# A change to a kernel

A Trainium2 kernel in Tile for eight cores. Each change is traced through the code before it is run; then its result is given, and at the end why.

## The reference

~~~python
import math
import jax, jax.numpy as jnp
from jax import lax
import numpy as np
D_MODEL = 1024
BATCH = 1
SEQ = 512
DEPTH = 1
MIX_WIDTH = D_MODEL
ATTN_WIDTH = D_MODEL // 2
CONV_WIDTH = MIX_WIDTH - ATTN_WIDTH
HEAD_DIM = 64
N_HEADS = ATTN_WIDTH // HEAD_DIM
ROT_DIM = HEAD_DIM // 4
ROPE_THETA = 500000.0
MOBA_BLOCK = 256
MOBA_TOP_K = 3
Q_CHUNK = 64
CONV_WIDTH_K = 31
D_FF = 4 * D_MODEL
EPS = 1e-6
IN_COLS = 3 * ATTN_WIDTH + 2 * CONV_WIDTH
kernel_name = "hybrid_moba_conformer_parallel_heads"
def rms_norm(x, g):
    xf = x.astype(jnp.float32)
    y = xf * lax.rsqrt(jnp.mean(xf * xf, axis=-1, keepdims=True) + EPS)
    return (y * g.astype(jnp.float32)).astype(x.dtype)
def layer_norm(x, g, b):
    xf = x.astype(jnp.float32)
    mu = jnp.mean(xf, axis=-1, keepdims=True)
    var = jnp.mean(jnp.square(xf - mu), axis=-1, keepdims=True)
    y = (xf - mu) * lax.rsqrt(var + EPS)
    return (y * g.astype(jnp.float32) + b.astype(jnp.float32)).astype(x.dtype)
def rope_tables(seq, dtype):
    half = ROT_DIM // 2
    inv_freq = ROPE_THETA ** (-jnp.arange(half, dtype=jnp.float32) * 2.0 / ROT_DIM)
    ang = jnp.arange(seq, dtype=jnp.float32)[:, None] * inv_freq[None, :]
    return jnp.cos(ang).astype(dtype), jnp.sin(ang).astype(dtype)
def partial_rope(x, cos, sin):
    half = ROT_DIM // 2
    x1 = x[..., :half]
    x2 = x[..., half:ROT_DIM]
    rot = jnp.concatenate([x1 * cos - x2 * sin, x2 * cos + x1 * sin], axis=-1)
    return jnp.concatenate([rot, x[..., ROT_DIM:]], axis=-1)
def moba_attention(q, k, v):
    B, H, S, Dh = q.shape
    s_pad = -(-S // MOBA_BLOCK) * MOBA_BLOCK
    padw = ((0, 0), (0, 0), (0, s_pad - S), (0, 0))
    q = jnp.pad(q, padw)
    k = jnp.pad(k, padw)
    v = jnp.pad(v, padw)
    nb = s_pad // MOBA_BLOCK
    k_blk = k.reshape(B, H, nb, MOBA_BLOCK, Dh)
    v_blk = v.reshape(B, H, nb, MOBA_BLOCK, Dh)
    k_mean = jnp.mean(k_blk.astype(jnp.float32), axis=3)
    gate = jnp.einsum('bhsd,bhnd->bhsn', q.astype(jnp.float32), k_mean)
    q_blk = jnp.arange(s_pad) // MOBA_BLOCK
    past = jnp.arange(nb)[None, :] < q_blk[:, None]
    gate = jnp.where(past[None, None], gate, -jnp.inf)
    n_sel = min(MOBA_TOP_K, max(nb - 1, 1))
    _, sel_idx = lax.top_k(gate, n_sel)
    sel_ok = sel_idx < q_blk[None, None, :, None]
    n_chunks = s_pad // Q_CHUNK
    q_c = jnp.moveaxis(q.reshape(B, H, n_chunks, Q_CHUNK, Dh), 2, 0)
    idx_c = jnp.moveaxis(sel_idx.reshape(B, H, n_chunks, Q_CHUNK, n_sel), 2, 0)
    ok_c = jnp.moveaxis(sel_ok.reshape(B, H, n_chunks, Q_CHUNK, n_sel), 2, 0)
    gather = jax.vmap(jax.vmap(lambda blocks, ix: blocks[ix]))
    scale = HEAD_DIM ** -0.5
    def step(args):
        c, qb, ix, ok = args
        start = c * Q_CHUNK
        own = start // MOBA_BLOCK
        k_own = lax.dynamic_index_in_dim(k_blk, own, axis=2, keepdims=False)
        v_own = lax.dynamic_index_in_dim(v_blk, own, axis=2, keepdims=False)
        qpos = start + jnp.arange(Q_CHUNK)
        kpos = own * MOBA_BLOCK + jnp.arange(MOBA_BLOCK)
        own_logits = jnp.einsum('bhqd,bhkd->bhqk', qb, k_own).astype(jnp.float32) * scale
        own_logits = jnp.where((kpos[None, :] <= qpos[:, None])[None, None], own_logits, -jnp.inf)
        k_sel = gather(k_blk, ix)
        v_sel = gather(v_blk, ix)
        sel_logits = jnp.einsum('bhqd,bhqjtd->bhqjt', qb, k_sel).astype(jnp.float32) * scale
        sel_logits = jnp.where(ok[..., None], sel_logits, -jnp.inf)
        sel_logits = sel_logits.reshape(B, H, Q_CHUNK, n_sel * MOBA_BLOCK)
        probs = jax.nn.softmax(jnp.concatenate([sel_logits, own_logits], axis=-1), axis=-1)
        probs = probs.astype(v.dtype)
        p_sel = probs[..., :n_sel * MOBA_BLOCK].reshape(B, H, Q_CHUNK, n_sel, MOBA_BLOCK)
        p_own = probs[..., n_sel * MOBA_BLOCK:]
        return (jnp.einsum('bhqjt,bhqjtd->bhqd', p_sel, v_sel)
                + jnp.einsum('bhqk,bhkd->bhqd', p_own, v_own))
    out = lax.map(step, (jnp.arange(n_chunks), q_c, idx_c, ok_c))
    out = jnp.moveaxis(out, 0, 2).reshape(B, H, s_pad, Dh)
    return out[:, :, :S]
def conformer_conv(u, b_glu, w_dw, b_dw, g_ln, b_ln):
    u = u + b_glu
    a, gte = jnp.split(u, 2, axis=-1)
    h = a * jax.nn.sigmoid(gte)
    h = lax.conv_general_dilated(h, w_dw, window_strides=(1,),
                                 padding=[(CONV_WIDTH_K - 1, 0)],
                                 dimension_numbers=('NWC', 'WIO', 'NWC'),
                                 feature_group_count=CONV_WIDTH) + b_dw
    h = layer_norm(h, g_ln, b_ln)
    return jax.nn.swish(h)
def setup_float32(seed: int = 0) -> dict:
    key = jax.random.key(0)
    ks = jax.random.split(key, 16)
    f32 = jnp.float32
    L = DEPTH
    nrm = lambda k, shape, fan: jax.random.normal(k, shape, f32) * fan ** -0.5
    return {
        "x": jax.random.normal(ks[0], (BATCH, SEQ, D_MODEL), f32),
        "g_mix_norm": 1.0 + 0.02 * jax.random.normal(ks[1], (L, D_MODEL), f32),
        "w_in": nrm(ks[2], (L, D_MODEL, IN_COLS), D_MODEL),
        "b_glu": 0.02 * jax.random.normal(ks[3], (L, 2 * CONV_WIDTH), f32),
        "w_dw": nrm(ks[4], (L, CONV_WIDTH_K, 1, CONV_WIDTH), CONV_WIDTH_K),
        "b_dw": 0.02 * jax.random.normal(ks[5], (L, CONV_WIDTH), f32),
        "g_conv_ln": 1.0 + 0.02 * jax.random.normal(ks[6], (L, CONV_WIDTH), f32),
        "b_conv_ln": 0.02 * jax.random.normal(ks[7], (L, CONV_WIDTH), f32),
        "w_out": nrm(ks[8], (L, MIX_WIDTH, D_MODEL), MIX_WIDTH),
        "g_mlp_norm": 1.0 + 0.02 * jax.random.normal(ks[9], (L, D_MODEL), f32),
        "w_mlp_in": nrm(ks[10], (L, D_MODEL, D_FF), D_MODEL),
        "w_mlp_out": nrm(ks[11], (L, D_FF, D_MODEL), D_FF),
        "g_final": 1.0 + 0.02 * jax.random.normal(ks[12], (D_MODEL,), f32),
    }
def reference_float32(x, g_mix_norm, w_in, b_glu, w_dw, b_dw, g_conv_ln, b_conv_ln,
              w_out, g_mlp_norm, w_mlp_in, w_mlp_out, g_final):
    B, S, _ = x.shape
    cos, sin = rope_tables(S, x.dtype)
    h = x
    for l in range(DEPTH):
        xn = rms_norm(h, g_mix_norm[l])
        proj = xn @ w_in[l]
        q, k, v, u = jnp.split(proj, [ATTN_WIDTH, 2 * ATTN_WIDTH, 3 * ATTN_WIDTH], axis=-1)
        to_heads = lambda t: t.reshape(B, S, N_HEADS, HEAD_DIM).transpose(0, 2, 1, 3)
        q = partial_rope(to_heads(q), cos, sin)
        k = partial_rope(to_heads(k), cos, sin)
        attn = moba_attention(q, k, to_heads(v))
        attn = attn.transpose(0, 2, 1, 3).reshape(B, S, ATTN_WIDTH)
        conv = conformer_conv(u, b_glu[l], w_dw[l], b_dw[l], g_conv_ln[l], b_conv_ln[l])
        mixed = jnp.concatenate([attn, conv], axis=-1)
        h = h + mixed @ w_out[l]
        hn = rms_norm(h, g_mlp_norm[l])
        ff = jnp.square(jax.nn.relu(hn @ w_mlp_in[l]))
        h = h + ff @ w_mlp_out[l]
    return rms_norm(h, g_final)
_drawn_inputs = setup_float32
def setup_float32(seed=0):
    import zlib
    import numpy as np
    out = dict(_drawn_inputs(seed))
    spreads = {}
    factors = {'g_mix_norm': 5.251,
     'b_glu': 17.136,
     'b_dw': 13.095,
     'g_conv_ln': 58.118,
     'b_conv_ln': 22.66,
     'g_mlp_norm': 10.697,
     'g_final': 23.416}
    for name, (base, spread) in spreads.items():
        noise = np.random.default_rng([zlib.crc32(name.encode()), seed]).standard_normal(out[name].shape)
        drawn = base * np.exp(spread * noise) if base else spread * noise
        out[name] = __import__('jax').numpy.asarray(drawn.astype(out[name].dtype))
    for name, factor in factors.items():
        out[name] = (out[name] * factor).astype(out[name].dtype)
    return out
def setup_inputs():
    return {k: jnp.asarray(v).astype(jnp.bfloat16) for k, v in setup_float32(0).items()}
def reference(**inputs):
    out = reference_float32(**{k: v.astype(jnp.float32) for k, v in inputs.items()})
    return jax.tree.map(lambda v: v.astype(jnp.bfloat16), out)
~~~

## The kernel

This version passes the check below. Lines that stand in the diff are not repeated here, as marked.

~~~python
import numpy as np
import ml_dtypes
from concourse import mybir, bass
BF = mybir.dt.bfloat16
F32 = mybir.dt.float32
AF = mybir.ActivationFunctionType
OP = mybir.AluOpType
AX = mybir.AxisListType
G = [list(range(8))]
EPS = 1e-6
# ... lines 11 to 16 stand in the diff
        "b_dw": (None, ALL),
    }
def _consts():
# ... lines 20 to 29 stand in the diff
            for b in range(2):
                k = 30 - 2 * m - b + q
# ... lines 32 to 122 stand in the diff
        for h in range(2):
# ... lines 124 to 178 stand in the diff
                    T.matmul(cp[:, 0:128], lhsT=wd[:, m, :, :].rearrange("p b c -> p (b c)"), rhs=hT[:, s0:s0 + 128],
                             start=(m == 0), stop=(m == 15))
# ... lines 181 to 281 stand in the diff
                    T.matmul(hp[:, 64 * o:64 * o + 64], lhsT=wo[k][:, 128 * o:128 * o + 128], rhs=cm[:, k, :],
                             start=False, stop=False, skip_group_check=True)
            for hf in range(2):
                for o in range(4 * hf, 4 * hf + 4):
                    for k in range(4):
                        T.matmul(hp[:, 64 * o:64 * o + 64], lhsT=wo[4 + k][:, 128 * o:128 * o + 128], rhs=ra[:, k, :],
                                 start=False, stop=(k == 3), skip_group_check=True)
            hpv = hp[:].rearrange("p (o t) -> p o t", o=8)
            hs = [st([128, 4, 64], BF, f"hs{i}") for i in range(2)]
            for hf in range(2):
                V.tensor_tensor(hs[hf][:], hpv[:, 4 * hf:4 * hf + 4, :],
                                gmlp[:, 4 * hf:4 * hf + 4].unsqueeze(2).to_broadcast([128, 4, 64]), OP.mult)
                inc = cc.remote_dma_broadcast_einops(hg[hf][:], hs[hf][:], remote_sem=sems[2 + hf], repeat="R p k t -> S p R k t")
                cc.wait_inc(sems[2 + hf], inc, acquire=[hg[hf][:]])
# ... lines 296 to 306 stand in the diff
            hq = st([128, 128], F32, "hq")
# ... lines 308 to 360 stand in the diff
~~~

## The check

Each version is built for the chip and then run in the instruction-level simulator with its race detector on. The run must end, and the outputs must be finite and agree with the reference within bounds. A version can fail by a data race, a semaphore race, a deadlock, NaN or inf, wrong values, a read of memory that it has not written, or a refusal by the build. The simulator fills memory that was never written with NaN and refuses most reads of bytes that still belong to an earlier tile. Tile gives a tile its slot at its first write; tiles of one tag take their slots in the order in which the code first writes them, while other ready work may be reordered; a deadlock over slots is found when the kernel is built.

## Change 1, to the kernel above

~~~diff
--- before.py
+++ after.py
@@ -11,6 +11,7 @@
 ALL = ("core_a", "core_b", "hbm")
 def input_shard_spec():
     return {
+        "x": (None, ALL, None),
         "w_mlp_in": (None, None, ALL),
         "w_mlp_out": (None, ALL, None),
         "w_dw": (None, None, None, ALL),
@@ -20,10 +21,9 @@
     bf = ml_dtypes.bfloat16
     p = np.arange(128)
     ident = np.eye(128, dtype=np.float32)
+    psel = (p[:, None] % 64 == p[None, :] % 64).astype(np.float32)
+    c0 = np.concatenate([ident, psel], axis=1)
     mask = np.where(p[None, :] <= p[:, None], 0.0, -1e30)
-    sel_e = (p[:, None] == 2 * np.arange(64)[None, :]).astype(np.float32)
-    sel_o = (p[:, None] == 2 * np.arange(64)[None, :] + 1).astype(np.float32)
-    d64 = (p[:, None] % 64 == np.arange(64)[None, :]).astype(np.float32)
     taps = np.zeros((2, 128, 33), np.float32)
     for q in range(2):
         for m in range(16):
@@ -32,91 +32,82 @@
                 if 0 <= k <= 30:
                     taps[q, k, m * 2 + b] = 0.5
         taps[q, 31, 32] = 1.0
+    perm = np.zeros((128, 128), np.float32)
+    for base in (0, 64):
+        for m in range(16):
+            perm[base + (m + 8) % 16, base + m] = 1.0
     win = np.zeros((128, 240), np.float32)
     win[p, 112 + p % 16] = 1.0
-    ssel = (p[:, None] % 16 == p[None, :] % 16).astype(np.float32) / 1024.0
-    gsel = np.zeros((128, 128), np.float32)
-    for cg in range(8):
-        gsel[24 + cg, cg * 16:(cg + 1) * 16] = 1.0
-    bsel = np.zeros((128, 128), np.float32)
-    bsel[32, :] = 1.0
-    one = np.full((128, 128), 1.0 / 512.0, np.float32)
-    c1 = np.concatenate([mask, sel_e, sel_o, d64, taps[0], taps[1], win, ssel, gsel, bsel, one], axis=1)
-    half = 8
-    inv = 500000.0 ** (-np.arange(half, dtype=np.float32) * 2.0 / 16)
+    c1 = np.concatenate([taps[0], taps[1], perm, mask, win], axis=1)
+    inv = 500000.0 ** (-np.arange(8, dtype=np.float32) * 2.0 / 16)
     ang = np.arange(512, dtype=np.float32)[:, None] * inv[None, :].astype(np.float32)
-    cos, sin = np.cos(ang), np.sin(ang)
-    tab = np.concatenate([cos, cos, -sin, sin], axis=1).astype(np.float32)
-    tab = tab.reshape(4, 128, 32).transpose(1, 0, 2).reshape(128, 128)
-    return ident.astype(bf), np.ascontiguousarray(c1).astype(bf), np.ascontiguousarray(tab)
+    cos, sin = np.cos(ang).T, np.sin(ang).T
+    tab = np.stack([np.concatenate([cos, cos]), np.concatenate([-sin, sin])], axis=1)
+    return c0.astype(bf), np.ascontiguousarray(c1).astype(bf), np.ascontiguousarray(tab.reshape(16, 1024)).astype(np.float32)
 def kernel(tc, ins, outs):
     nc = tc.nc
     V, A, T, P, SP = nc.vector, nc.scalar, nc.tensor, nc.gpsimd, nc.sync
-    ident_np, c1_np, tab_np = _consts()
-    d_ident = nc.inline_tensor(ident_np, name="c_ident")
+    c0_np, c1_np, tab_np = _consts()
+    d_c0 = nc.inline_tensor(c0_np, name="c_zero")
     d_c1 = nc.inline_tensor(c1_np, name="c_one")
     d_tab = nc.inline_tensor(tab_np, name="c_tab")
     NC1 = c1_np.shape[1]
     pid = nc.sync.partition_id()
     x = ins["x"]
     out = outs[0]
-    with tc.sbuf_pool(name="sb", bufs=1) as sb, tc.psum_pool(name="pp", bufs=8) as pp:
+    with tc.sbuf_pool(name="sb", bufs=1) as sb, tc.psum_pool(name="pp", bufs=8) as pp, tc.manual_schedule():
         def st(shape, dt, name):
             return sb.tile(shape, dt, name=name, tag=name)
         def ps(name):
             return pp.tile([128, 512], F32, name=name, tag="ps")
         def psb(name):
             return pp.tile([128, 1024], BF, name=name, tag="ps")
+        rx = [st([128, 8, 4, 64], BF, f"rx{i}") for i in range(2)]
         rc = st([128, 4, 64], BF, "rc")
         ra = st([128, 4, 64], BF, "ra")
         hg = [st([128, 8, 4, 64], BF, f"hg{i}") for i in range(2)]
         rp = [st([128, 1024], BF, f"rp{i}") for i in range(4)]
         fo = [st([128, 1024], BF, f"fo{i}") for i in range(4)]
-        ident = st([128, 128], BF, "ident")
+        c0 = st([128, 256], BF, "c0")
         c1 = st([128, NC1], BF, "c1")
-        tab = st([128, 4, 32], F32, "tab")
-        xt = [st([128, 1024], BF, f"x{j}") for j in range(4)]
+        tab = st([128, 2, 512], F32, "tab")
+        xo = st([128, 512], BF, "xo")
         win = st([128, 8, 320], BF, "win")
-        vec = st([128, 128], BF, "vec")
+        vA = st([128, 128], BF, "vA")
+        vB = st([128, 128], BF, "vB")
+        gfin = st([128, 128], BF, "gfin")
         wt = st([128, 192], BF, "wt")
-        xo = st([128, 1024], BF, "xo")
         wo = [st([128, 1024], BF, f"wo{k}") for k in range(8)]
         w1 = [st([128, 4, 512], BF, f"w1{h}") for h in range(2)]
         w2 = [st([128, 1024], BF, f"w2{k}") for k in range(4)]
-        P.memset(vec[:], 0.0)
-        P.memset(wt[:], 0.0)
-        P.memset(xo[:], 0.0)
-        dummy = st([128, 1], F32, "dummy")
-        V.memset(dummy[:], 0.0)
-        nhalf = st([128, 64], F32, "nhalf")
-        P.memset(nhalf[:], -0.5)
-        epst = st([128, 1], F32, "epst")
-        V.memset(epst[:], EPS)
-        A.activation(dummy[:], dummy[:], AF.Exp)
-        A.dma_start(out=ident[:], in_=d_ident[:, :])
-        SP.dma_start(out=xt[0][:], in_=x[0, 0:128, :])
+        LNEXP = "natural_log_exp_and_others"
+        for h in range(2):
+            SP.dma_start(out=xo[64 * h:64 * h + 64, :], in_=x[0, :, 512 * h:512 * h + 512])
+        A.dma_start(out=c0[:], in_=d_c0[:, :])
+        V.memset(vA[:], 0.0)
+        V.memset(vB[:], 0.0)
+        V.memset(wt[:], 0.0)
+        A.dma_start(out=vA[0:8, :], in_=ins["g_mix_norm"][0].rearrange("(k p) -> k p", p=128))
+        A.preload_act_table_set(LNEXP)
         wv = ins["w_in"][0].rearrange("(k p) (g c) -> p k g c", p=128, c=512)
-        for h in range(2):
-            for g in range(5):
-                sg = (2, 1, 0, 3, 4)[g]
-                SP.dma_start(out=win[:, 4 * h:4 * h + 4, g * 64:(g + 1) * 64],
-                             in_=wv[:, 4 * h:4 * h + 4, sg, bass.ds(pid * 64, 64)])
-            SP.dma_start(out=xt[1 + h][:], in_=x[0, 128 * (1 + h):128 * (2 + h), :])
-        SP.dma_start(out=xt[3][:], in_=x[0, 384:512, :])
-        A.dma_start(out=vec[0:8, :], in_=ins["g_mix_norm"][0].rearrange("(k p) -> k p", p=128))
-        A.dma_start(out=c1[:], in_=d_c1[:, :])
-        A.dma_start(out=tab[:], in_=d_tab[:, :].rearrange("p (j c) -> p j c", j=4))
-        A.dma_start(out=vec[8:16, :], in_=ins["g_mlp_norm"][0].rearrange("(k p) -> k p", p=128))
-        A.dma_start(out=vec[16:20, :].rearrange("a (r b) -> a r b", r=8),
-                    in_=ins["g_conv_ln"][0].rearrange("(r a b) -> a r b", a=4, b=16))
-        A.dma_start(out=vec[20:24, :].rearrange("a (r b) -> a r b", r=8),
-                    in_=ins["b_conv_ln"][0].rearrange("(r a b) -> a r b", a=4, b=16))
-        A.dma_start(out=vec[24:32, :], in_=ins["g_final"][:].rearrange("(k p) -> k p", p=128))
-        SP.dma_start(out=vec[32:33, :].rearrange("o (g c) -> o g c", g=2),
-                     in_=ins["b_glu"][:, :].rearrange("o (g c) -> o g c", g=2)[:, :, bass.ds(pid * 64, 64)])
-        A.dma_start(out=wt[0:31, 64:128], in_=ins["w_dw"][0, :, 0, :])
-        A.dma_start(out=wt[31:32, 64:128], in_=ins["b_dw"][:, :])
-        SP.dma_start(out=xo[0:64, :], in_=x[0, bass.ds(pid * 64, 64), :])
+        for h, gs in ((0, ((192, 3), (256, 4))), (1, ((64, 0), (128, 1), (0, 2)))):
+            for dst, g in gs:
+                SP.dma_start(out=win[:, :, dst:dst + 64], in_=wv[:, :, g, bass.ds(pid * 64, 64)])
+            if h == 0:
+                SP.dma_start(out=c1[:], in_=d_c1[:, :])
+                SP.dma_start(out=wt[0:31, 64:128], in_=ins["w_dw"][0, :, 0, :])
+                SP.dma_start(out=wt[31:32, 64:128], in_=ins["b_dw"][:, :])
+                SP.dma_start(out=vB[0:1, :].rearrange("o (g c) -> o g c", g=2),
+                             in_=ins["b_glu"][:, :].rearrange("o (g c) -> o g c", g=2)[:, :, bass.ds(pid * 64, 64)])
+                SP.dma_start(out=vB[8:16, :], in_=ins["g_mlp_norm"][0].rearrange("(k p) -> k p", p=128))
+                SP.dma_start(out=vB[16:20, :].rearrange("a (r b) -> a r b", r=8),
+                             in_=ins["g_conv_ln"][0].rearrange("(r a b) -> a r b", a=4, b=16))
+                SP.dma_start(out=vB[20:24, :].rearrange("a (r b) -> a r b", r=8),
+                             in_=ins["b_conv_ln"][0].rearrange("(r a b) -> a r b", a=4, b=16))
+        P.memset(tab[:, 0, :], 1.0)
+        P.memset(tab[:, 1, :], 0.0)
+        for b in (0, 64):
+            SP.dma_start(out=tab[b:b + 16, :, :], in_=d_tab[:, :].rearrange("d (s t) -> d s t", s=2))
         wov = ins["w_out"][0].rearrange("(h r a b) n -> h a r b n", h=2, r=8, a=4, b=16)
         for k in range(8):
             SP.dma_start(out=wo[k][:], in_=wov[1 - k // 4, k % 4])
@@ -124,55 +115,107 @@
             SP.dma_start(out=w1[h][:], in_=ins["w_mlp_in"][0, 512 * h:512 * h + 512, :].rearrange("(k p) n -> p k n", p=128))
         for k in range(4):
             SP.dma_start(out=w2[k][:], in_=ins["w_mlp_out"][0, 128 * k:128 * k + 128, :])
+        SP.dma_start(out=gfin[:], in_=ins["g_final"][:].rearrange("(g o c) -> g o c", o=1, c=128).to_broadcast([8, 16, 128]))
+        ident, psel_b = c0[:, 0:128], c0[:, 128:256]
         off = [0]
         def cs(n):
             r = c1[:, off[0]:off[0] + n]
             off[0] += n
             return r
-        maskc, sel_e, sel_o, d64 = cs(128), cs(64), cs(64), cs(64)
-        tap0, tap1, winc, ssel_b, gsel, bsel, onec = cs(33), cs(33), cs(240), cs(128), cs(128), cs(128), cs(128)
-        with tc.collective(replica_groups=G, shared_outs=[rc[:], ra[:]] + [t[:] for t in hg + rp + fo], sems=12) as cc:
+        tap0, tap1, perm, maskc, winc = cs(33), cs(33), cs(128), cs(128), cs(240)
+        epst = st([128, 1], F32, "epst")
+        V.memset(epst[:], EPS)
+        onec = st([128, 128], BF, "onec")
+        V.memset(onec[:], 1.0 / 512.0)
+        hT = st([128, 272], BF, "hT")
+        V.memset(hT[:, 0:16], 0.0)
+        kT = st([128, 512], BF, "kT")
+        V.memset(kT[64:128, :], 0.0)
+        vtm = st([128, 4, 128], BF, "vtm")
+        V.memset(vtm[:], 0.0)
+        psel = st([128, 128], F32, "psel")
+        hz = st([128, 8 * 528], BF, "hz")
+        P.memset(hz[:], 0.0)
+        with tc.collective(replica_groups=G, shared_outs=[rc[:], ra[:]] + [t[:] for t in rx + hg + rp + fo], sems=14) as cc:
             sems = cc.sems
+            V.tensor_copy(psel[:], psel_b)
+            sq = st([128, 512], BF, "sq")
+            ms = st([128, 4], F32, "ms")
+            A.activation(sq[:], xo[:], AF.Square, scale=1.0 / 32.0, accum_out=ms[:, 0:1])
             vps = psb("vps")
-            T.transpose(vps[:, 0:128], vec[:], ident[:])
-            vT = st([128, 32], F32, "vT")
-            V.tensor_copy(vT[:], vps[:, 0:32])
-            gmix, gmlp, gcv, bcv = vT[:, 0:8], vT[:, 8:16], vT[:, 16:20], vT[:, 20:24]
-            gcv2 = st([128, 8], F32, "gcv2")
-            V.tensor_scalar(gcv2[:], vT[:, 16:24], 0.5, None, OP.mult)
+            T.transpose(vps[:, 0:128], vA[:], ident)
+            gmix = st([128, 8], F32, "gmix")
+            V.tensor_copy(gmix[:], vps[:, 0:8])
+            mp_ = ps("msps")
+            T.matmul(mp_[:, 0:1], lhsT=psel[:], rhs=ms[:, 0:1], start=True, stop=True)
+            A.activation(ms[:, 1:2], mp_[:, 0:1], AF.Ln, bias=epst[:])
+            A.activation(ms[:, 2:3], ms[:, 1:2], AF.Exp, scale=-0.5)
+            xn = st([128, 512], BF, "xn")
+            V.tensor_scalar(xn[:], xo[:], ms[:, 2:3], None, OP.mult)
+            tp = psb("tp")
+            for b in range(4):
+                T.transpose(tp[:, b * 128:(b + 1) * 128], xn[:, b * 128:(b + 1) * 128], ident)
+            tpv = tp[:, 0:512].rearrange("p (b h t) -> p h b t", b=4, h=2)
+            xs = [st([128, 4, 64], BF, f"xs{i}") for i in range(2)]
+            for h in range(2):
+                V.tensor_tensor(xs[h][:], tpv[:, h], gmix[:, 4 * h:4 * h + 4].unsqueeze(2).to_broadcast([128, 4, 64]), OP.mult)
+                inc = cc.remote_dma_broadcast_einops(rx[h][:], xs[h][:], remote_sem=sems[12 + h], repeat="R p k t -> S p R k t")
+                cc.wait_inc(sems[12 + h], inc, acquire=[rx[h][:]])
+            A.activation(ms[:, 3:4], ms[:, 2:3], AF.Tanh)
+            T.transpose(vps[:, 128:256], vB[:], ident)
+            vT = st([128, 24], F32, "vT")
+            V.tensor_copy(vT[:], vps[:, 128:152])
+            bgl, gmlp, gcv, bcv = vT[:, 0:1], vT[:, 8:16], vT[:, 16:20], vT[:, 20:24]
+            hb = st([128, 1], F32, "hb")
+            V.tensor_scalar(hb[:], bgl, 0.5, None, OP.mult)
             gb = ps("gb")
-            T.matmul(gb[:, 0:128], lhsT=gsel, rhs=vec[:], start=True, stop=False, skip_group_check=True)
-            T.matmul(gb[:, 128:256], lhsT=bsel, rhs=vec[:], start=False, stop=False, skip_group_check=True)
-            T.matmul(gb[:, 256:289], lhsT=wt[:, 64:192], rhs=tap0, start=False, stop=False, skip_group_check=True)
-            T.matmul(gb[:, 256:289], lhsT=wt[:, 0:128], rhs=tap1, start=False, stop=True, skip_group_check=True)
-            gfb = st([128, 256], F32, "gfb")
-            V.tensor_copy(gfb[:], gb[:, 0:256])
-            gfin, bglu = gfb[:, 0:128], gfb[:, 128:256]
+            T.matmul(gb[:, 0:33], lhsT=wt[:, 64:192], rhs=tap0, start=True, stop=False)
+            T.matmul(gb[:, 0:33], lhsT=wt[:, 0:128], rhs=tap1, start=False, stop=True)
             tw = st([128, 33], F32, "tw")
-            V.tensor_copy(tw[:], gb[:, 256:289])
+            V.tensor_copy(tw[:], gb[:, 0:33])
             wd = st([128, 16, 2, 64], BF, "wd")
+            d64 = st([128, 64], BF, "d64")
+            V.tensor_copy(d64[0:64, :], ident[0:64, 0:64])
+            V.tensor_copy(d64[64:128, :], ident[64:128, 64:128])
             for m in range(16):
+                V.tensor_tensor(wd[:, m], d64[:].unsqueeze(1).to_broadcast([128, 2, 64]),
+                                tw[:, 2 * m:2 * m + 2].unsqueeze(2).to_broadcast([128, 2, 64]), OP.mult)
+            pu, pq, pv = ps("pu"), ps("pq"), ps("pv")
+            for h in range(2):
+                for dst, c in ((pu, 192), (pq, 64), (pv, 0)):
+                    for k in range(4):
+                        T.matmul(dst[:], lhsT=win[:, 4 * h + k, c:c + 128], rhs=rx[h][:, :, k, :],
+                                 start=(h == 0 and k == 0), stop=(h == 1 and k == 3))
+            th = st([64, 512], F32, "th")
+            ya = st([64, 512], F32, "ya")
+            for q in range(2):
+                s = slice(256 * q, 256 * q + 256)
+                A.activation(th[:, s], pu[64:128, s], AF.Tanh, scale=0.5, bias=hb[64:128, :])
+                V.tensor_scalar(ya[:, s], pu[0:64, s], vT[0:64, 0:1], None, OP.add)
+                thv = th[:, s].rearrange("c (s b) -> c b s", b=2)
+                yav = ya[:, s].rearrange("c (s b) -> c b s", b=2)
                 for b in range(2):
-                    P.tensor_scalar(wd[:, m, b, :], d64, tw[:, 2 * m + b:2 * m + b + 1], None, OP.mult)
-            ssel = st([128, 128], F32, "ssel")
-            P.tensor_copy(ssel[:], ssel_b)
-            hz = st([128, 8 * 528], BF, "hz")
-            P.memset(hz[:], 0.0)
-            xT = [st([128, 8, 128], BF, f"xT{j}") for j in range(4)]
-            hT = st([128, 272], BF, "hT")
-            V.memset(hT[:, 0:16], 0.0)
-            kvq = [st([128, 256], BF, f"kvq{j}") for j in range(4)]
-            hh = [st([128, 192], BF, f"hh{j}") for j in range(4)]
-            kqT = st([128, 2, 512], BF, "kqT")
-            oT = st([64, 512], BF, "oT")
+                    V.scalar_tensor_tensor(hT[64 * b:64 * b + 64, 16 + 128 * q:144 + 128 * q], thv[:, b], 1.0, yav[:, b], OP.add, OP.mult)
+            qkb = st([128, 512], BF, "qkb")
+            A.activation(qkb[:], pq[:], AF.Copy)
+            A.preload_act_table_set(LNEXP)
+            t1 = st([128, 512], F32, "t1")
+            t2 = st([128, 512], F32, "t2")
+            qT = st([128, 512], BF, "qT")
+            V.tensor_tensor(t1[:], pq[:], tab[:, 0, :], OP.mult)
+            sw = ps("sw")
+            T.matmul(sw[:], lhsT=perm, rhs=qkb[:], start=True, stop=True)
+            V.tensor_tensor(t2[:], sw[:], tab[:, 1, :], OP.mult)
+            V.tensor_tensor(kT[0:64, :], t1[64:128, :], t2[64:128, :], OP.add)
+            V.tensor_tensor(qT[:], t1[:], t2[:], OP.add)
+            vfm = st([128, 512], BF, "vfm")
+            A.activation(vfm[:], pv[:], AF.Copy)
+            vtp = psb("vtp")
+            for j in range(4):
+                T.transpose(vtp[:, 128 * j:128 * j + 128], vfm[:, 128 * j:128 * j + 128], ident)
+            A.activation(vtm[:, :, 0:64], vtp[:, 0:512].rearrange("p (j d) -> p j d", j=4)[:, :, 0:64], AF.Copy)
             cn = st([64, 512], BF, "cn")
-            for j in range(4):
-                P.memset(kvq[j][:, 192:256], 0.0)
-                P.memset(hh[j][:], 0.0)
-            sq = st([128, 1024], BF, "sq")
-            ms = st([128, 8], F32, "ms")
-            rstd = st([128, 4], F32, "rstd")
-            def conv_half(h):
+            for h in range(2):
                 cp = ps("cp")
                 for m in range(16):
                     s0 = 16 + 128 * h - m
@@ -181,101 +224,90 @@
                 cnv = cn[:, 256 * h:256 * h + 256].rearrange("c (s b) -> c b s", b=2)
                 V.tensor_scalar(cnv[:, 0, :], cp[0:64, 0:128], tw[0:64, 32:33], None, OP.add)
                 A.activation(cnv[:, 1, :], cp[64:128, 0:128], AF.Identity, bias=tw[64:128, 32:33])
-            for j in range(4):
-                A.activation(sq[:], xt[j][:], AF.Square, scale=1.0 / 32.0, accum_out=ms[:, j:j + 1])
-                P.tensor_scalar(ms[:, 4 + j:5 + j], ms[:, j:j + 1], EPS, None, OP.add)
-                P.tensor_tensor(rstd[:, j:j + 1], ms[:, 4 + j:5 + j], nhalf[:, 0:1], OP.pow)
-                tp = psb("tp")
-                for k in range(8):
-                    T.transpose(tp[:, k * 128:(k + 1) * 128], xt[j][:, k * 128:(k + 1) * 128], ident[:])
-                tpv = tp[:].rearrange("p (k t) -> p k t", k=8)
-                V.tensor_tensor(xT[j][:, 0:5, :], tpv[:, 0:5, :], gmix[:, 0:5].unsqueeze(2).to_broadcast([128, 5, 128]), OP.mult)
-                for k in range(5, 8):
-                    A.activation(xT[j][:, k, :], tpv[:, k, :], AF.Copy, scale=gmix[:, k:k + 1])
-                pj = ps("pj")
-                for k in range(8):
-                    T.matmul(pj[:, 0:320], lhsT=xT[j][:, k, :], rhs=win[:, k, :], start=(k == 0), stop=(k == 7))
-                r = rstd[:, j:j + 1]
-                ub = st([128, 128], F32, f"ub{j}")
-                V.scalar_tensor_tensor(ub[:], pj[:, 192:320], r, bglu, OP.mult, OP.add)
-                th = st([128, 64], F32, f"th{j}")
-                A.activation(th[:], ub[:, 64:128], AF.Tanh, scale=0.5)
-                V.scalar_tensor_tensor(hh[j][:, 64:128], th[:], 1.0, ub[:, 0:64], OP.add, OP.mult)
-                A.activation(kvq[j][:, 0:192], pj[:, 0:192], AF.Copy, scale=r)
-                pv = pj[:, 64:192].rearrange("p (g d) -> p g d", g=2)
-                t1 = st([128, 2, 16], F32, f"ra{j}")
-                t2 = st([128, 2, 16], F32, f"rb{j}")
-                V.scalar_tensor_tensor(t1[:], pv[:, :, 0:16], r, tab[:, j:j + 1, 0:16].to_broadcast([128, 2, 16]), OP.mult, OP.mult)
-                V.scalar_tensor_tensor(t2[:, :, 0:8], pv[:, :, 8:16], r, tab[:, j:j + 1, 16:24].to_broadcast([128, 2, 8]), OP.mult, OP.mult)
-                V.scalar_tensor_tensor(t2[:, :, 8:16], pv[:, :, 0:8], r, tab[:, j:j + 1, 24:32].to_broadcast([128, 2, 8]), OP.mult, OP.mult)
-                kv = kvq[j][:, 64:192].rearrange("p (g d) -> p g d", g=2)
-                V.tensor_tensor(kv[:, :, 0:16], t1[:], t2[:], OP.add)
-                kp = psb("kp")
-                T.transpose(kp[:, 0:128], kvq[j][:, 64:192], ident[:])
-                T.transpose(kp[:, 128:256], kvq[j][:, 128:256], ident[:])
-                V.tensor_copy(kqT[:, :, 128 * j:128 * j + 128], kp[:, 0:256].rearrange("p (g t) -> p g t", g=2))
-                hp = ps("hp")
-                T.matmul(hp[:, 0:64], lhsT=hh[j][:, 64:192], rhs=sel_e, start=True, stop=False)
-                T.matmul(hp[:, 0:64], lhsT=hh[j][:, 0:128], rhs=sel_o, start=False, stop=True)
-                A.activation(hT[:, 16 + 64 * j:80 + 64 * j], hp[:, 0:64], AF.Copy)
-                if j % 2 == 1:
-                    conv_half(j // 2)
-                n = 128 * (j + 1)
-                sp = ps("sp")
-                T.matmul(sp[:, 0:n], lhsT=kqT[:, 1, 128 * j:n], rhs=kqT[:, 0, 0:n], start=True, stop=False, skip_group_check=True)
-                T.matmul(sp[:, n - 128:n], lhsT=ident[:], rhs=maskc, start=False, stop=True, skip_group_check=True)
-                mx = st([128, 4], F32, f"mx{j}")
-                V.tensor_reduce(mx[:, 0:1], sp[:, 0:n], AX.X, OP.max)
-                V.tensor_scalar(mx[:, 1:2], mx[:, 0:1], -0.125, None, OP.mult)
-                pr = st([128, n], BF, f"pr{j}")
-                A.activation(pr[:], sp[:, 0:n], AF.Exp, bias=mx[:, 1:2], scale=0.125, accum_out=mx[:, 2:3])
-                V.reciprocal(mx[:, 3:4], mx[:, 2:3])
-                dg = st([128, 128], BF, f"dg{j}")
-                V.tensor_scalar(dg[:], ident[:], mx[:, 3:4], None, OP.mult)
-                pt = ps("pt")
-                for kb in range(j + 1):
-                    T.matmul(pt[:, kb * 128:(kb + 1) * 128], lhsT=pr[:, kb * 128:(kb + 1) * 128], rhs=dg[:],
-                             start=(kb == 0), stop=(kb == j), skip_group_check=True)
-                pts = st([128, n], BF, f"pts{j}")
-                V.tensor_copy(pts[:], pt[:, 0:n])
-                op_ = ps("op")
-                for kb in range(j + 1):
-                    T.matmul(op_[:, 0:128], lhsT=kvq[kb][:, 0:128], rhs=pts[:, kb * 128:(kb + 1) * 128],
-                             start=(kb == 0), stop=(kb == j))
-                V.tensor_copy(oT[:, 128 * j:128 * j + 128], op_[0:64, 0:128])
             A2A = "R (a b) (S t) -> S (R b) a t"
             inc = cc.remote_dma_broadcast_einops(rc[:], cn[:], remote_sem=sems[0], rearrange=A2A, sizes={"a": 4, "b": 16, "t": 64})
             cc.wait_inc(sems[0], inc, acquire=[rc[:]])
+            oT = st([64, 512], BF, "oT")
+            mx = [st([128, 4], F32, f"mx{j}") for j in range(4)]
+            pr = [st([128, 128 * (j + 1)], BF, f"pr{j}") for j in range(4)]
+            dg = [st([128, 128], BF, f"dg{j}") for j in range(4)]
+            pts = [st([128, 128 * (j + 1)], BF, f"pts{j}") for j in range(4)]
+            def scores(j):
+                n = 128 * (j + 1)
+                sp = ps("sp")
+                T.matmul(sp[:, 0:n], lhsT=qT[:, 128 * j:n], rhs=kT[:, 0:n], start=True, stop=False, skip_group_check=True)
+                T.matmul(sp[:, n - 128:n], lhsT=ident, rhs=maskc, start=False, stop=True, skip_group_check=True)
+                V.tensor_reduce(mx[j][:, 0:1], sp[:, 0:n], AX.X, OP.max)
+                V.tensor_scalar(mx[j][:, 1:2], mx[j][:, 0:1], -0.125, None, OP.mult)
+                A.activation(pr[j][:], sp[:, 0:n], AF.Exp, bias=mx[j][:, 1:2], scale=0.125, accum_out=mx[j][:, 2:3])
+            def norm(j):
+                V.reciprocal(mx[j][:, 3:4], mx[j][:, 2:3])
+                V.tensor_scalar(dg[j][:], ident, mx[j][:, 3:4], None, OP.mult)
+            def ptrans(j):
+                n = 128 * (j + 1)
+                pt = ps("pt")
+                for kb in range(j + 1):
+                    T.matmul(pt[:, kb * 128:(kb + 1) * 128], lhsT=pr[j][:, kb * 128:(kb + 1) * 128], rhs=dg[j][:],
+                             start=(kb == 0), stop=(kb == j), skip_group_check=True)
+                if j % 2 == 0:
+                    V.tensor_copy(pts[j][:], pt[:, 0:n])
+                else:
+                    A.activation(pts[j][:], pt[:, 0:n], AF.Copy)
+            def pv_mm(j):
+                op_ = ps("op")
+                for kb in range(j + 1):
+                    T.matmul(op_[:, 0:128], lhsT=vtm[:, kb, :], rhs=pts[j][:, kb * 128:(kb + 1) * 128],
+                             start=(kb == 0), stop=(kb == j))
+                V.tensor_copy(oT[:, 128 * j:128 * j + 128], op_[0:64, 0:128])
+            scores(3)
+            scores(2)
+            norm(3)
+            scores(1)
+            norm(2)
+            ptrans(3)
+            scores(0)
+            norm(1)
+            ptrans(2)
+            pv_mm(3)
+            norm(0)
+            ptrans(1)
+            pv_mm(2)
+            ptrans(0)
+            pv_mm(1)
+            pv_mm(0)
             inc = cc.remote_dma_broadcast_einops(ra[:], oT[:], remote_sem=sems[1], rearrange=A2A, sizes={"a": 4, "b": 16, "t": 64})
             cc.wait_inc(sems[1], inc, acquire=[ra[:]])
             lm = ps("lm")
             for a in range(4):
-                T.matmul(lm[:, 0:64], lhsT=onec, rhs=rc[:, a, :], start=(a == 0), stop=(a == 3))
+                T.matmul(lm[:, 0:64], lhsT=onec[:], rhs=rc[:, a, :], start=(a == 0), stop=(a == 3))
             dcv = st([128, 4, 64], F32, "dcv")
             dsq = st([128, 4, 64], BF, "dsq")
-            mean = st([128, 64], F32, "mean")
-            V.tensor_copy(mean[:], lm[:, 0:64])
-            V.tensor_tensor(dcv[:], rc[:], mean[:].unsqueeze(1).to_broadcast([128, 4, 64]), OP.subtract)
-            V.tensor_tensor(dsq[:], dcv[:], dcv[:], OP.mult)
+            V.tensor_tensor(dcv[:], rc[:], lm[:, 0:64].unsqueeze(1).to_broadcast([128, 4, 64]), OP.subtract)
+            A.activation(dsq[:], dcv[:], AF.Square)
+            dgn = st([128, 4, 64], F32, "dgn")
+            V.tensor_tensor(dgn[:], dcv[:], gcv.unsqueeze(2).to_broadcast([128, 4, 64]), OP.mult)
             lv = ps("lv")
             for a in range(4):
-                T.matmul(lv[:, 0:64], lhsT=onec, rhs=dsq[:, a, :], start=(a == 0), stop=(a == 3))
-            lr = st([128, 64], F32, "lr")
-            lvs = st([128, 64], F32, "lvs")
-            A.activation(lvs[:], lv[:, 0:64], AF.Identity, bias=epst[:])
-            P.tensor_tensor(lr[:], lvs[:], nhalf[:], OP.pow)
+                T.matmul(lv[:, 0:64], lhsT=onec[:], rhs=dsq[:, a, :], start=(a == 0), stop=(a == 3))
+            lr = st([128, 2, 64], F32, "lr")
+            A.activation(lr[:, 0], lv[:, 0:64], AF.Ln, bias=epst[:])
+            A.activation(lr[:, 1], lr[:, 0], AF.Exp, scale=-0.5)
             zz = st([128, 4, 64], F32, "zz")
-            V.tensor_tensor(zz[:], dcv[:], lr[:].unsqueeze(1).to_broadcast([128, 4, 64]), OP.mult)
-            tz = st([128, 4, 64], F32, "tz")
+            V.tensor_tensor(zz[:], dgn[:], lr[:, 1:2].to_broadcast([128, 4, 64]), OP.mult)
             z2 = st([128, 4, 64], F32, "z2")
+            V.tensor_tensor(z2[:], zz[:], bcv.unsqueeze(2).to_broadcast([128, 4, 64]), OP.add)
+            ez = st([128, 256], F32, "ez")
+            A.activation(ez[:], z2[:].rearrange("p a t -> p (a t)"), AF.Exp, scale=-1.0)
+            sd = st([128, 256], F32, "sd")
+            V.tensor_scalar(sd[:], ez[:], 1e30, 1.0, OP.min, OP.add)
+            sr = st([128, 256], F32, "sr")
+            V.reciprocal(sr[:], sd[:])
             cm = st([128, 4, 64], BF, "cm")
-            for a in range(4):
-                V.tensor_scalar(z2[:, a, :], zz[:, a, :], gcv2[:, a:a + 1], gcv2[:, 4 + a:5 + a], OP.mult, OP.add)
-                A.activation(tz[:, a, :], zz[:, a, :], AF.Tanh, scale=gcv2[:, a:a + 1], bias=gcv2[:, 4 + a:5 + a])
-            V.scalar_tensor_tensor(cm[:], tz[:], 1.0, z2[:], OP.add, OP.mult)
+            V.tensor_tensor(cm[:].rearrange("p a t -> p (a t)"), z2[:].rearrange("p a t -> p (a t)"), sr[:], OP.mult)
             hp = ps("hps")
             for o in range(8):
-                T.matmul(hp[:, 64 * o:64 * o + 64], lhsT=xo[:, 128 * o:128 * o + 128], rhs=ident[:, 0:64],
+                b = o % 4
+                T.matmul(hp[:, 64 * o:64 * o + 64], lhsT=xo[:, 128 * b:128 * b + 128], rhs=ident[:, 64 * (o // 4):64 * (o // 4) + 64],
                          start=(o == 0), stop=False, skip_group_check=True)
             for k in range(4):
                 for o in range(8):
@@ -296,11 +328,14 @@
             hzv = hz[:].rearrange("p (c y) -> p c y", y=528)
             A.activation(hzv[:, :, 0:512].rearrange("p c (j i) -> p c j i", i=128)[:, :, :, 0:16],
                          hpv.rearrange("p c (j i) -> p c j i", i=16), AF.Copy)
+            ssel = st([128, 8, 16], F32, "ssel")
+            V.tensor_scalar(ssel[:], winc[:, 112:128].unsqueeze(1).to_broadcast([128, 8, 16]), 1.0 / 1024.0, None, OP.mult)
+            sselm = ssel[:].rearrange("p a b -> p (a b)")
             hc_ps = ps("hc")
             for j in range(4):
                 for c in range(8):
                     o0 = c * 512 + j * 128
-                    T.matmul(hc_ps[:, 128 * j:128 * j + 128], lhsT=hz[:, o0:o0 + 128], rhs=ident[:],
+                    T.matmul(hc_ps[:, 128 * j:128 * j + 128], lhsT=hz[:, o0:o0 + 128], rhs=ident,
                              start=(c == 0 and j == 0), stop=(c == 7), skip_group_check=True)
             hcg = st([128, 4, 128], F32, "hcg")
             V.tensor_copy(hcg[:], hc_ps[:].rearrange("p (j c) -> p j c", j=4))
@@ -308,53 +343,66 @@
             hss = st([128, 4], F32, "hss")
             for j in range(4):
                 A.activation(hq[:], hcg[:, j, :], AF.Square, accum_out=hss[:, j:j + 1])
-            hsp = ps("hsp")
-            T.matmul(hsp[:, 0:4], lhsT=ssel[:], rhs=hss[:], start=True, stop=True)
-            s2 = st([128, 4], F32, "s2")
-            s2a = st([128, 4], F32, "s2a")
-            V.tensor_scalar(s2a[:], hsp[:, 0:4], EPS, None, OP.add)
-            V.reciprocal(s2[:], s2a[:])
             ff = [st([128, 512], BF, f"ff{f}") for f in range(4)]
             fps = [ps(f"fp{f}") for f in range(4)]
             for hf in range(2):
                 for f in range(4):
                     for k in range(4):
-                        T.matmul(fps[f][:], lhsT=w1[hf][:, k, 128 * f:128 * f + 128], rhs=hg[hf][:, :, k, :].rearrange("p r (j i) -> p j r i", i=16),
+                        T.matmul(fps[f][:], lhsT=w1[hf][:, k, 128 * f:128 * f + 128],
+                                 rhs=hg[hf][:, :, k, :].rearrange("p r (j i) -> p j r i", i=16),
                                  start=(hf == 0 and k == 0), stop=(hf == 1 and k == 3))
             for f in range(4):
                 rl = st([128, 512], BF, f"rl{f}")
                 A.activation(rl[:], fps[f][:], AF.Relu)
                 V.tensor_tensor(ff[f][:], rl[:], rl[:], OP.mult)
             outv = out[0].rearrange("(r j i) f -> j r i f", r=8, i=16)
-            for j in range(4):
+            s2 = st([128, 8], F32, "s2")
+            def mlp2(j):
                 mo = st([128, 1024], BF, f"mo{j}")
                 for n in range(2):
                     mp = ps("mp")
                     for f in range(4):
-                        lt = ff[f][:, 128 * j:128 * j + 128]
-                        T.matmul(mp[:], lhsT=lt, rhs=w2[f][:, 512 * n:512 * n + 512], start=(f == 0), stop=(f == 3))
+                        T.matmul(mp[:], lhsT=ff[f][:, 128 * j:128 * j + 128], rhs=w2[f][:, 512 * n:512 * n + 512], start=(f == 0), stop=(f == 3))
                     if n == 0:
                         V.tensor_copy(mo[:, 0:512], mp[:])
                     else:
                         A.activation(mo[:, 512:1024], mp[:], AF.Copy)
                 inc = cc.remote_dma_broadcast_einops(rp[j][:], mo[:], remote_sem=sems[4 + j], rearrange="R (S i) f -> S (R i) f", sizes={"i": 16})
                 cc.wait_inc(sems[4 + j], inc, acquire=[rp[j][:]])
+            fv = [st([128, 128], F32, f"fv{j}") for j in range(4)]
+            fss = [st([128, 4], F32, f"fss{j}") for j in range(4)]
+            def reduce(j):
                 rs = ps("rs")
                 for c in range(8):
                     w0 = (7 - c) * 16
                     T.matmul(rs[:, 0:128], lhsT=winc[:, w0:w0 + 128], rhs=rp[j][:, 128 * c:128 * c + 128],
                              start=(c == 0), stop=(c == 7))
-                fv = st([128, 128], F32, f"fv{j}")
-                V.scalar_tensor_tensor(fv[:], rs[:, 0:128], s2[:, j:j + 1], hcg[:, j, :], OP.mult, OP.add)
+                V.scalar_tensor_tensor(fv[j][:], rs[:, 0:128], s2[:, 4 + j:5 + j], hcg[:, j, :], OP.mult, OP.add)
                 fq = st([128, 128], F32, f"fq{j}")
-                fss = st([128, 4], F32, f"fss{j}")
-                A.activation(fq[:], fv[:], AF.Square, accum_out=fss[:, 0:1])
+                A.activation(fq[:], fv[j][:], AF.Square, accum_out=fss[j][:, 0:1])
+            def final(j):
                 rq = ps("rq")
-                T.matmul(rq[:, 0:1], lhsT=ssel[:], rhs=fss[:, 0:1], start=True, stop=True)
-                A.activation(fss[:, 1:2], rq[:, 0:1], AF.Sqrt, bias=epst[:])
+                T.matmul(rq[:, 0:1], lhsT=sselm, rhs=fss[j][:, 0:1], start=True, stop=True)
+                A.activation(fss[j][:, 1:2], rq[:, 0:1], AF.Ln, bias=epst[:])
+                A.activation(fss[j][:, 2:3], fss[j][:, 1:2], AF.Exp, scale=-0.5)
                 ob = st([128, 128], BF, f"ob{j}")
-                V.reciprocal(fss[:, 2:3], fss[:, 1:2])
-                V.scalar_tensor_tensor(ob[:], fv[:], fss[:, 2:3], gfin, OP.mult, OP.mult)
+                V.scalar_tensor_tensor(ob[:], fv[j][:], fss[j][:, 2:3], gfin[:], OP.mult, OP.mult)
                 inc = cc.remote_dma_broadcast_einops(fo[j][:], ob[:], remote_sem=sems[8 + j], repeat="R (c i) f -> S (R i) (c f)", sizes={"i": 16})
                 cc.wait_inc(sems[8 + j], inc, acquire=[fo[j][:]])
                 SP.dma_start(out=outv[j], in_=fo[j][:])
+            mlp2(0)
+            hsp = ps("hsp")
+            T.matmul(hsp[:, 0:4], lhsT=sselm, rhs=hss[:], start=True, stop=True)
+            V.tensor_scalar(s2[:, 0:4], hsp[:, 0:4], EPS, None, OP.add)
+            V.reciprocal(s2[:, 4:8], s2[:, 0:4])
+            mlp2(1)
+            mlp2(2)
+            reduce(0)
+            mlp2(3)
+            final(0)
+            reduce(1)
+            final(1)
+            reduce(2)
+            final(2)
+            reduce(3)
+            final(3)
~~~

### Trace

1. The diff, hunk by hunk.
 - Shard spec: `x` becomes 64 rows per core.
 - `_consts`: `c0` = ident and psel; `c1` = two taps, `perm`, `mask`, `win`; `tab` is feature-major, 16 x 1024.
 - Allocation and loads: `rx` is new, `xt` goes, `vec` splits into `vA`, `vB`, `gfin`; `xo` becomes [128,512]; `tc.manual_schedule()` is entered.
 - Collective opening: 14 semaphores; the local norm is broadcast through `rx` on `sems[12]`, `sems[13]`.
 - Projection, rope, conv and attention become feature-major; attention is split into `scores`, `norm`, `ptrans`, `pv_mm`.
 - Layer norm and swish: Ln/Exp instead of pow, Exp/reciprocal instead of Tanh.
 - Tail: `ssel` from `winc`; `mlp2`, `reduce`, `final` interleaved; tag `ps` keeps 8 banks.

2. Constants. The widths of `c1` are 33, 33, 128, 128, 240, and the `cs` calls take tap0, tap1, perm, maskc, winc in that order. `tab` stacks two [16,512] arrays on axis 1, so "d (s t) -> d s t" gives cos, then signed sin. Rows 16..63 and 80..127 come from `P.memset(tab[:, 0, :], 1.0)` and the zero memset, and the DMAs follow those memsets on the same tile. Every byte is filled.

3. Loads. `xo` rows 0..63 hold columns 0..511 and rows 64..127 hold columns 512..1023, so both halves are written. `win` gets v at 0, q at 64, k at 128, the two u halves at 192 and 256: 320 columns. Is [128,128] from [8,16,128] acceptable for `gfin`? The unchanged `wo[k][:]` load has the same form, [128,1024] from [8,16,1024]. Row 16g+i receives g_final chunk g, which is what `gsel` produced.

4. Local norm. `ms[:, 0:1]` is a half-row sum over 1024, and `psel` adds partitions p and p+64. For b=0, h=1, `tpv` selects x[t, 512+c], and the multiplier is `gmix[:, 4:5]`, feature block 4. For b=3, h=0 it is block 3. `ms` columns 0, 1, 2 are each written before use.

5. Broadcast. `rx[h]` is [128,8,4,64], the same shape and `repeat` string as `hg`. Indices 12 and 13 lie below 14, and no other use shares them: 0..1, 2..3, 4..7, 8..11 are the rest. Could a send wait on a peer that waits in turn? Every core sends h=0 before its wait for h=0, so the increments come from work already issued. `rx` is in `shared_outs` and has no earlier writer.

6. Projection. `rx[h][:, :, k, :]` is [128,8,64], 512 columns, token 64R+t. `pu` has a in 0..63 and gate in 64..127; `pq` has q then k; `pv` has v then q. Start falls on h=0,k=0 and stop on h=1,k=3, one bank each, 2 KiB. The three groups lie in three different banks.

7. GLU and conv. `th` takes partitions 64..127 into 0..63 with its bias on 64..127, the same movement as `cnv[:, 1, :]` with `tw[64:128]`. For q=1, `hT` columns 144..271 are written, the last of 272; columns 0..15 are memset. Even tokens land in rows 0..63 and odd ones in 64..127, as `sel_e` and `sel_o` did. The 0.5 of the sigmoid remains in the taps. `d64[64:128]` copies ident's lower block, giving p%64 == c.

8. Rope and scores. `perm` yields row (m+8)%16 at m; the signed sine gives x1 cos - x2 sin and x2 cos + x1 sin. `kT[0:64]` adds two inputs that both start at partition 64, the same quadrant; the Trainium skill warns about two SBUF inputs of one VectorE instruction in different quadrants, and none here has them. `qT` rows 64..127 hold finite k, multiplied by zeros from `V.memset(kT[64:128, :], 0.0)`. For j=3, n=512 fills one bank. Two key blocks make selected plus own attention plain causal, as before.

9. Bank slots. First writes run vps 1, msps 2, tp 3, gb 4, pu 5, pq 6, pv 7, sw 8, then vtp as the ninth. `vps` has its last reader in `V.tensor_copy(vT[:], ...)`, far earlier. In attention the order is sp3, sp2, sp1, pt3, sp0, pt2, op3, pt1, op2, pt0, op1, op0; each reused slot's readers were written earlier. At the tail, lm, lv, hps, hc, fp0..fp3 make eight; `mp` reuses lm, and `hsp` comes later still. No slot waits on code below it.

10. `ptrans(3)` needs `dg[3]`, written by `norm(3)` after `scores(3)`; `ptrans(0)` follows `norm(0)`. `reduce(0)` reads `s2[:, 4:5]`, written after `mlp2(0)`. `final(j)` follows `reduce(j)` for each j. Nothing is read ahead of its writer.

11. Attention output. `vtm[:, :, 0:64]` takes v; columns 64..127 are memset. `oT` is copied from `op_[0:64]`. Correct layout.

12. Layer norm. `lm` is read from PSUM as one VectorE input, the other from SBUF, within the one-PSUM-input rule. `dgn * lr + bcv` equals the reference affine.

13. Swish. Does `A.activation(ez[:], ..., AF.Exp, scale=-1.0)` overflow? `g_conv_ln` is about 58, so a normalized value below about -1.53 gives an argument above 88.7; several percent of elements do. `ez` can then hold inf. `V.tensor_scalar(sd[:], ez[:], 1e30, 1.0, OP.min, OP.add)` follows at once, so `sd` is at most 1e30 and `sr` at least 1e-30. `z2 * sr` is then about -1e-28, against a true value near zero. Only `ez` may be infinite; no inf reaches another tile, and no inf times zero arises. The ScalarE tables have a high saturation cubic for such inputs, but the Trainium skill does not say what exp's returns. Whether an inf confined to a scratch tile counts as "on the way" stays the open risk.

14. Residual. For o=5, b=1, ident columns 64..127 pick `xo` rows 64..127, feature 512+128+f = 640+f. Block 5 matches `lhsT=xo[:, 128 * b:...]`.

15. Tail. `ssel` from `winc[:, 112:128]` is p%16 == i over 1024, repeated 8 times, equal to the old matrix. Ln and Exp with scale -0.5 give the reciprocal root. Every `rp[j]` and `fo[j]` keeps its own semaphore, and all cores follow one order.

16. Weighing. Layouts, first writes, slots and semaphores all close. The riskiest new value is `ez`, closed downstream by `OP.min` with 1e30; a strict check of that intermediate would give E. The forecast is that the version passes, with non-finite `ez` as the main alternative.

Verdict before the run: it passes the check (chance of passing: 66 in 100).

### Result

The version produced NaN or inf.

~~~text
concourse.bass_interp.WorkerFailure: Worker process crashed during simulation: 1 (exit code 1), 2 (exit code 1), 3 (exit code 1), 4 (exit code 1), 5 (exit code 1), 6 (exit code 1), 7 (exit code 1)
Worker 1 raised bass_rust.NonfiniteError: dt.float32@z2_460_set:[[256, 128], [1, 256]]_acted has 2015 nonfinite elements, 6.1492919921875%
(The other workers' errors are in this exception's `raised`, and on stderr.)
~~~

## Trying a fix

Step 13 left this as its open risk. Worker 1 reports `z2_460_set`, read as [128,256] and `_acted`, with 2015 nonfinite elements, 6.149% of 32768: the `Exp` output itself, before `OP.min`. A repair that keeps this `Exp` must bound its argument.

~~~diff
--- before.py
+++ after.py
@@ -298,5 +298,6 @@
             V.tensor_tensor(z2[:], zz[:], bcv.unsqueeze(2).to_broadcast([128, 4, 64]), OP.add)
             ez = st([128, 256], F32, "ez")
-            A.activation(ez[:], z2[:].rearrange("p a t -> p (a t)"), AF.Exp, scale=-1.0)
+            V.tensor_scalar(ez[:], z2[:].rearrange("p a t -> p (a t)"), -60.0, None, OP.max)
+            A.activation(ez[:], ez[:], AF.Exp, scale=-1.0)
             sd = st([128, 256], F32, "sd")
             V.tensor_scalar(sd[:], ez[:], 1e30, 1.0, OP.min, OP.add)
~~~

The argument of `Exp` is at most 60, so `ez` is at most about 1.1e26 and its reciprocal stays a normal fp32 number. Original `z2` still enters the product, where clamped elements come out near zero, as swish requires. The elementwise in-place activation adds no tile and no semaphore. The main risk is a second fault in the rewritten tail, which the stopped run may have hidden. Chance of passing: 84 in 100.

The patched version passed the check.

The run confirms that `Exp` with its argument bounded stays finite and that the rewritten tail holds no second fault this check finds; the patched version was not run on a chip. The patch cures the overflow at its origin and keeps the Exp/reciprocal swish. It costs one more VectorE instruction, and `OP.min` with 1e30 now changes nothing, since `ez` stays near 1.1e26 at most.

## Why change 1 failed

The deciding rule is the check's: "NaN or inf" fails a version, and the message shows it applied to the activation's own result, before `V.tensor_scalar(sd[:], ez[:], 1e30, 1.0, OP.min, OP.add)` can clamp it. The first kernel was protected by its Tanh form, which is bounded.

On a chip only the checker objects: an overflowed `ez` becomes 1e30 under `OP.min` and `cm` is practically zero. No chip run shows this.

The trace in hindsight. Step 13 found the overflow, its size and the line, then let it go with "no inf reaches another tile". Step 16 treated it as "closed downstream by `OP.min` with 1e30".

What was assumed is that a later clamp excuses an inf already produced. The check lists "NaN or inf" among the failures without limiting it to the outputs, and `ez` is written before `sd`. With the gain factor 58.118 and `scale=-1.0` the overflow depends on no schedule, so it deserved more weight than an open risk.

On what exp returns there, the Trainium skill's page "ScalarE: Activation LUTs" describes exp as overflowing far positive, so inf was the value to expect. The patched version adds a bound on the argument, where step 13's own figure of 88.7 asked for it.

To carry over. When a change replaces Tanh by Exp in a sigmoid or swish, work out from the gains how large Exp's argument can get, and where it can pass about 88.7, bound it before the instruction. A `min` on the result comes too late for a check that tests each activation's result.
